# A change to a kernel

A Trainium2 kernel in raw Bass. Each change is traced through the code before it is run; then its result is given, and at the end why.

## The inputs

From the reference program:

~~~python
D_MODEL = 1024
BATCH = 1
SEQ = 256
DEPTH = 2
HEAD_DIM = 64
GROUP_W = D_MODEL // 4
MIX_W = 4 * GROUP_W
DIFF_HEADS = GROUP_W // HEAD_DIM
DIFF_QK_DIM = HEAD_DIM // 2
CONV_W = GROUP_W
CONV_KERNEL = 31
GMLP_HEADS = GROUP_W // HEAD_DIM
GMLP_W = GROUP_W
CHUNK = 128
FOX_HEADS = GROUP_W // HEAD_DIM
FOX_W = GROUP_W
D_FF = ((8 * D_MODEL // 3 + 127) // 128) * 128
Q_BLOCK = 128
N_MOD = 9
EPS = 1e-6
NEG_INF = -1e30
DIFF_Q0 = 0
DIFF_K0 = DIFF_Q0 + DIFF_HEADS * 2 * DIFF_QK_DIM
DIFF_V0 = DIFF_K0 + DIFF_HEADS * 2 * DIFF_QK_DIM
CONV0 = DIFF_V0 + DIFF_HEADS * HEAD_DIM
GMLP0 = CONV0 + 2 * CONV_W
FOX_Q0 = GMLP0 + 2 * GMLP_W
FOX_K0 = FOX_Q0 + FOX_W
FOX_V0 = FOX_K0 + FOX_W
FOX_F0 = FOX_V0 + FOX_W
IN_COLS = FOX_F0 + FOX_HEADS
HG_HEADS = 4
HG_DK = 128
HG_DV = 128
HG_WIDTH = HG_HEADS * HG_DK
HG_CHUNK = 64
AT_HEADS = 8
AT_KV_HEADS = 2
AT_HEAD_DIM = 64
AT_WIDTH = AT_HEADS * AT_HEAD_DIM
AT_KV_WIDTH = AT_KV_HEADS * AT_HEAD_DIM
WINDOW = 128
ATT_BLOCK = 128
def setup_inputs(seed=0):
    out = dict(first_inputs(seed))
    for name, value in second_inputs(seed + 1).items():
        if name != "x":
            out[name + "_2"] = value
    return out
def setup_inputs(seed=0):
    import zlib
    import numpy as np
    out = dict(_drawn_inputs(seed))
    spreads = {}
    factors = {'diff_qk_g': 5.321,
     'diff_out_g': 3.071,
     'conv_b': 4.621,
     'conv_norm_g': 3.65,
     'conv_norm_b': 8.0,
     'gmlp_norm_g': 7.01,
     'gmlp_norm_b': 8.0,
     'fox_qk_g': 8.0}
    for name, (base, spread) in spreads.items():
        noise = np.random.default_rng([zlib.crc32(name.encode()), seed]).standard_normal(out[name].shape)
        drawn = base * np.exp(spread * noise) if base else spread * noise
        out[name] = __import__('jax').numpy.asarray(drawn.astype(out[name].dtype))
    for name, factor in factors.items():
        out[name] = (out[name] * factor).astype(out[name].dtype)
    return out
~~~

## The kernel

This version passes the check below. Parts that the changes do not touch are left out, as marked.

~~~python
import math
from contextlib import ExitStack
import concourse.bass as bass
from concourse import mybir
ALU = mybir.AluOpType
ACT = mybir.ActivationFunctionType
AX = mybir.AxisListType
F32 = mybir.dt.float32
F32R = mybir.dt.float32r
BF16 = mybir.dt.bfloat16
I32 = mybir.dt.int32
U8 = mybir.dt.uint8
P = 128
# ... lines 14 to 29 left out
class Steps:
    def __init__(self, eng, sem):
        self.eng, self.sem, self.k = eng, sem, 0
    def __call__(self, ins):
        ins.then_inc(self.sem, 1)
        self.k += 1
        self.eng.wait_ge(self.sem, self.k)
def program(nc, x, c, ada_w, ada_b, norm_g, ffn1_w_in, ffn1_w_out, ffn2_w_in, ffn2_w_out, w_in, w_out,
# ... lines 38 to 42 left out
    S = x.shape[1]
# ... lines 44 to 56 left out
    with ExitStack() as ctx:
# ... lines 58 to 76 left out
        ident = sb("ident", [P, P])
# ... lines 78 to 83 left out
        ones_row = sb("ones_row", [P, P])
# ... lines 85 to 113 left out
        nrm = side[:, 2560:3328].rearrange("p (a b) -> p a b", a=3)
        xs = u8[:, :].rearrange("p (a d) -> p a d", a=2)
        hid32 = u8[:, 0:512].rearrange("p (a f) -> p a f", a=2)
        prod = sq8[:, 0:512].rearrange("p (a f) -> p a f", a=2)
        rtmp = sq8[:, 0:1024].rearrange("p (f d) -> p f d", f=2)
        junk = sq8[:, 1024:2048].rearrange("p (f d) -> p f d", f=2)
        sig = sq8[:, 1536:2048].rearrange("p (a f) -> p a f", a=2)
        lasth, lastl = xh[:, 0:4, P:2 * P], xl[:, 0:4, P:2 * P]
        class Carve:
            def __init__(self):
                self.at = 0
            def __call__(self, *shape):
                n = 1
                for s in shape:
                    n *= s
                ap = arena[:, self.at:self.at + n]
                self.at += n
                assert self.at <= ARENA, self.at
                if len(shape) == 2:
                    ap = ap.rearrange("p (a b) -> p a b", a=shape[0])
                if len(shape) == 3:
                    ap = ap.rearrange("p (a b c) -> p a b c", a=shape[0], b=shape[1])
                return ap
        c1 = Carve()
        acc = c1(3072)
        adam = c1(2, 1024)
# ... lines 140 to 147 stand in the diff
        accg = arena[:, 9216:10240]
        adag = arena[:, 5120:6144]
        T0 = 3072 + 2048 + 5632
        wsn = arena[:, T0:T0 + 1024].rearrange("p (a b) -> p a b", a=8)
        lraw = arena[:, T0 + 1024:T0 + 1280].rearrange("p (a b) -> p a b", a=8)
        lprod = arena[:, T0 + 1280:T0 + 1408].rearrange("p (a b) -> p a b", a=4)
        craw, csig, cs = (arena[0:4 * KC, T0 + i * P:T0 + i * P + P] for i in range(3))
        x0 = sq8[:, 0:1024].rearrange("p (c t) -> p c t", c=KC // 2)
        tri = nrm[:, 0, 0:P]
        stage = arena[:, T0 + 1792:T0 + 2048].rearrange("p (a b) -> p a b", a=2)
        c2 = Carve()
        HQ, HG, HF, HK = c2(4, S), c2(4, S), c2(4, S), c2(4, S)
        HC = c2(4, S)
        HV = c2(2, 512)
        AQ = c2(4, S)
        AK = c2(S)
        AV = c2(2, P)
        GA = c2(16, S)
        AT = c2(12, P)
        wmask = c2(384)
        dist = c2(384)
        iot2 = arena[:, 0:384].bitcast(I32)
        S1 = u8[:, 0:1536].rearrange("p (h k) -> p h k", h=4)
        PT1 = sq8[:, 0:1536]
# ... lines 172 to 176 left out
        def sem(name):
            return ctx.enter_context(nc.semaphore(name))
        raw_loaded = [sem(f"raw_loaded{i}") for i in range(3)]
        hi_done, lo_done, unit_used = sem("hi_done"), sem("lo_done"), sem("unit_used")
        x_loaded, c_loaded, out_stored = sem("x_loaded"), sem("c_loaded"), sem("out_stored")
        stage_loaded, smalls_loaded = sem("stage_loaded"), sem("smalls_loaded")
        ada0_loaded = [sem(f"ada0_loaded{i}") for i in range(6)]
        ada0_used = sem("ada0_used")
        adag_loaded, adag_used = sem("adag_loaded"), sem("adag_used")
        adam_loaded = [sem(f"adam_loaded{i}") for i in range(2)]
        adam_used = sem("adam_used")
        acc_zeroed, acc_init, accg_init = sem("acc_zeroed"), sem("acc_init"), sem("accg_init")
        mod_summed, mod_read = sem("mod_summed"), sem("mod_read")
        gate0_summed, gate0_read = sem("gate0_summed"), sem("gate0_read")
        gain_loaded, gate_loaded = sem("gain_loaded"), sem("gate_loaded")
        consts_ready, consts2_ready, dconsts_ready = sem("consts_ready"), sem("consts2_ready"), sem("dconsts_ready")
        ones_ready = sem("ones_ready")
        setup_turned, setup_kept = sem("setup_turned"), sem("setup_kept")
        cond_made, cond_turned, root0_made = sem("cond_made"), sem("cond_turned"), sem("root0_made")
        cond_ready, ada0_summed, late_loaded = sem("cond_ready"), sem("ada0_summed"), sem("late_loaded")
        x0_made = [sem("x0_made0"), sem("x0_made1")]
        dve_step, pe_step, act_step, pool_step = sem("dve_step"), sem("pe_step"), sem("act_step"), sem("pool_step")
        sp_waited, pool_waited, dve_waited = sem("sp_waited"), sem("pool_waited"), sem("dve_waited")
        act_setup = sem("act_setup")
        acc_done, h_ready, sq_ready, ysq_ready = sem("acc_done"), sem("h_ready"), sem("sq_ready"), sem("ysq_ready")
        xs_ready, xt_done, xh_ready, x_ready = sem("xs_ready"), sem("xt_done"), sem("xh_ready"), sem("x_ready")
        rest_done, minus_ready, r_ready = sem("rest_done"), sem("minus_ready"), sem("r_ready")
        gu_ready, sig_ready = sem("gu_ready"), sem("sig_ready")
# ... lines 205 to 210 stand in the diff
        mix_names = ("convsig", "conv_in", "conv_done", "foxqk_sq", "foxqk_r", "foxqk", "diffqk_sq", "diffqk",
                     "fx", "fl", "foxcum", "scores", "scores_read", "nmax", "probs", "pnorm", "pturned", "pt",
                     "pv", "outh", "o", "gu_sq", "gu_t", "gu_e", "gu", "lnv", "lny", "gv", "gmix", "dout_sq",
                     "gmixed", "cmean", "cvar_sq", "cexp", "cy", "dout", "craw",
                     "sq", "convsum", "habs", "hroot", "lam", "sigm", "silu", "hz", "hz1", "hz2", "hz3", "hz4", "ld", "le", "lx", "lmm", "sunk", "esink",
                     "hpv", "hsq", "gates", "branch", "mixed", "mixh", "hcum", "taken", "hgs", "hfin", "att_read")
        s = {n: sem(n) for n in mix_names}
        def cols8(w, l, at, n=256):
            return w.rearrange("l (c p) n -> l p c n", p=P)[l, :, :, at:at + n]
        def half4(w, l, half, at):
            v = w.rearrange("l (h c p) n -> (l h) p c n", c=4, p=P)
            return v[2 * l + half:2 * l + half + 1, :, :, bass.ds(at, 256)].rearrange("l p c n -> p (l c) n")
        def rows2(w, l, g, n):
            v = w.rearrange("l (g f p) n -> (l g) p f n", f=2, p=P)
            return v[bass.ds(l * n + g, 1)].rearrange("l p f n -> p (l f) n")
        def cols4(w, l, at):
            return w.rearrange("l (c p) n -> l p c n", p=P)[l, :, :, at:at + 512]
        def as8(t, j):
            return t[:, j, :].rearrange("p (c n) -> p c n", c=8)
        def as2(t, j):
            return t[:, j, :].rearrange("p (f n) -> p f n", f=2)
        def as4(t, j):
            return t[:, j, :].rearrange("p (c n) -> p c n", c=4)
        class Layer:
# ... lines 235 to 240 left out
            def turn(self, k, i=0):
                return self.u0 // 3 + k // 3 + i
            def sub(self, j):
                return self.n0 + j
            def ffn(self, j):
                return 2 * (2 * self.b + self.l) + j // 2
            def event(self, e):
                return (LAYERS * EVENTS[0] if self.b else 0) + self.l * EVENTS[self.b] + e
        def layers():
            return [Layer(blk, l) for blk in range(2) for l in range(LAYERS)]
        def parts(blk):
            k = 0
            for j, kind in enumerate(PARTS):
                yield kind, j, k
                k += UNITS[(kind, blk)]
        LAST = [L.unit(k0 + UNITS[(kind, L.b)] - 1) for L in layers() for kind, _, k0 in parts(L.b)]
        def acc_ready(eng, n, a, f):
            if a and f:
                eng.wait_ge(unit_used, LAST[n] + 4)
            else:
                eng.wait_ge(acc_done, 3 * n + 2 * a + f + 1)
        ON_PE = (2, 4, 5)
        def before0(i, pe):
            return sum((k in ON_PE) == pe for k in range(i))
# ... lines 265 to 270 stand in the diff
            return (6, 2)[a] if n in (1, 4) else ACC + 2 * a
        def sumb(m):
            return 1 if m in (2, 5) else MB
        def unit_form(L, k):
            return "F" if L.b == 0 and k == FFN_UNITS + 3 else "T"
        def rows(a, pattern):
            return a.rearrange(pattern, p=P)
        stage_rows = [
            (stage[0:4, 0, :], rows(conv_b, "l (c p) -> (l c) p")),
            (stage[4:8, 0, :], rows(conv_norm_g, "l (c p) -> (l c) p")),
            (stage[8:12, 0, :], rows(conv_norm_b, "l (c p) -> (l c) p")),
            (stage[12:20, 0, :], rows(hgrn_lower_bounds_2, "l (h p) -> (l h) p")),
            (stage[20:22, 0, :], hgrn_head_gain_2)]
        for l in range(LAYERS):
            for g in range(TAPGROUPS):
                n, at = min(4, CONVK - 4 * g), 64 * l + 8 * g
                stage_rows.append((stage[at:at + 8, 1, 0:32 * n].rearrange("p (j c) -> p j c", j=n),
                                   conv_w[l, 4 * g:4 * g + n].rearrange("j (x c) -> x j c", c=32)))
        STAGES, STAGE_ROWS = len(stage_rows), (22, P)
        CB, CG, CN, HLB, HGN, CW = 0, 4, 8, 12, 20, P
        def everywhere(a, n=P):
            return a.partition_broadcast(n)
        lates = [(foxg[64 * r:64 * r + 64, :], fox_qk_g.rearrange("l t d -> d (l t)")) for r in range(2)]
        lates += [(diffg[32 * r:32 * r + 32, :], diff_qk_g.rearrange("l t d -> d (l t)")) for r in range(4)]
# ... lines 295 to 316 left out
        def _(sp):
# ... lines 318 to 321 left out
            def load(L, k, pieces, i=0):
                sp.wait_ge(lo_done, L.unit(k, i) + 1)
                sp.sem_inc(sp_waited, 1)
# ... lines 325 to 342 left out
            def setup_loads(part):
                if part < 0:
                    sp.wait_ge(consts_ready, 1)
                    sp.sem_inc(sp_waited, 1)
# ... lines 347 to 355 left out
            for L in layers():
                for kind, j, k0 in parts(L.b):
                    n, l = L.sub(j), L.l
                    m = n + 1 if n < 5 else 0
                    if kind == "ffn":
# ... lines 361 to 371 left out
                        def tile_of(two, odd, t):
                            q = 3 * odd + t
                            sp.wait_ge(adam_used, ADAM[m] + 6 * two + (q + 1))
                            sp.sem_inc(sp_waited, 1)
# ... lines 376 to 379 left out
                        def group(i, two=None, odd=0):
# ... lines 381 to 396 left out
                            if n in GATED and two is not None:
                                sp.wait_ge(adag_used, 2 * two + (KC * GATED.index(n) + odd + 1))
                                sp.sem_inc(sp_waited, 1)
# ... lines 400 to 416 left out
                    def tiles(i):
                        first = {3: 0, 4: 2, 6: 4, 8: 6, 9: 8, 10: 10, 11: 12, 12: 14}
                        for q in range(first[i], first[i] + 2) if i in first else ():
                            sp.wait_ge(adam_used, ADAM[m] + q + 1)
                            sp.sem_inc(sp_waited, 1)
# ... lines 422 to 453 left out
            for a in range(2):
                for f in range(2):
                    sp.wait_ge(h_ready, 4 * (SUBS - 1) + 2 * a + f + 1)
                    sp.sem_inc(sp_waited, 1)
# ... lines 458 to 495 left out
        def _(pe):
# ... lines 497 to 510 left out
            pe.transpose(ps[:, 0, 0:4 * KC], cs[:, :], ident[0:4 * KC, 0:4 * KC]).then_inc(cond_turned, 1)
            def mod_columns(f):
                return [(4 * j + q, 1024 * j + 512 * f + P * q) for j in range(2) for q in range(4)]
            def mod_direct(i):
                f, k = divmod(i, KC)
                pe.wait_ge(ada0_loaded[i % 6], 16 * (i // 6 + 1))
                for at in range(KC):
                    w = adaf[:, i % 6, at // 4, P * (at % 4):P * (at % 4) + P]
                    ins = pe.matmul(ps[:, 6 + f, at:at + 1], w, condT[:, 0, k:k + 1],
                                    start=(at == 0 and i == 2), stop=False, skip_group_check=True)
# ... lines 521 to 525 left out
            for a in range(2):
                pe.wait_ge(xs_ready, 2 * a + 2)
                for kc in range(KC):
                    ins = pe.transpose(turned0(kc)[:, a * P:a * P + P], xs[:, a, kc * P:kc * P + P], ident[:, :])
# ... lines 530 to 533 left out
            def mod_sums(f):
                pe.wait_ge(ada0_used, before0(KC * f + KC, False))
                for at, col in mod_columns(f):
                    ins = pe.matmul(ps[:, 6 + f, at:at + 1], acc[:, col:col + P], ones_col[:, 0:1], start=(f == 1 and at == 0),
                                    stop=True, skip_group_check=True)
# ... lines 539 to 560 left out
            def turn_setup(part):
                if part == 0:
                    pe.wait_ge(stage_loaded, STAGES * 16)
                    pe.wait_ge(smalls_loaded, SMALLS * 16)
                    for t, n in enumerate(STAGE_ROWS):
                        ins = pe.transpose(ps[:, HT, t * P:t * P + n], stage[0:n, t, :], ident[0:n, 0:n])
                else:
                    for i in range(4):
                        ins = pe.transpose(ps[:, (HT, MB)[part - 1], i * P:i * P + P], wsn[:, 4 * part - 4 + i, :],
                                           ident[:, :])
                ins.then_inc(setup_turned, 1)
            def modulation(m, q):
# ... lines 573 to 575 left out
                pe.matmul(ps[:, sumb(m), :], ones_row[:, :], acc[:, 512 * q:512 * q + 512], start=True,
                          stop=True).then_inc(mod_summed, 1)
            def gate0(n, q):
# ... lines 579 to 585 left out
                pe.matmul(ps[:, MB, :], ones_row[:, :], accg[:, 512 * q:512 * q + 512], start=True,
                          stop=True).then_inc(gate0_summed, 1)
            def turn_x(n, a, f):
# ... lines 589 to 591 left out
                for q in range(4):
                    ins = pe.matmul(ps[:, XT + f, q * P:q * P + P],
                                    xs[:, a, 512 * f + q * P:512 * f + q * P + P], ident[:, :], is_transpose=True,
                                    start=(q == 0), stop=True, skip_group_check=True)
                ins.then_inc(xt_done, 1)
            def rest_x(n, a, f):
                pe.wait_ge(xh_ready, 4 * n + 2 * a + f + 1)
                pe.matmul(ps[:, XT + f, :], minus[:, :], xh[:, 4 * f:4 * f + 4, a * P:a * P + P], start=False, stop=True,
                          skip_group_check=True).then_inc(rest_done, 1)
            def ffn(L, n, j, k0):
# ... lines 602 to 624 left out
                def turn_last(a):
                    pe.wait_ge(h32_ready, 2 * (g0 + GROUPS - 1) + a + 1)
                    for f in range(2):
                        ins = pe.transpose(ps[:, HT + a, f * P:f * P + P],
                                           hid32[:, a, f * P:f * P + P], ident[:, :])
                    ins.then_inc(tail_turned, 1)
                def turn_hid(g):
                    pe.wait_ge(h32_ready, 2 * (g0 + g) + 2)
                    for f in range(2):
                        for a in range(2):
                            ins = pe.transpose(ps[:, HT, f * S + a * P:f * S + a * P + P],
                                               hid32[:, a, f * P:f * P + P], ident[:, :])
                    ins.then_inc(ht_done, 1)
                def down(k, a, fs=(0, 1)):
                    wh, wl = as2(whi, k % 3), as2(wlo, k % 3)
                    t = slice(a * P, a * P + P)
                    for f in fs:
                        ah, al = hidh[:, f, t], hidl[:, f, t]
                        for b in range(2):
                            ins = tok3(ps[:, ACC + 2 * a + b, :], ah, al,
                                       wh[:, f, 512 * b:512 * b + 512], wl[:, f, 512 * b:512 * b + 512],
                                       skip_group_check=True)
                    return ins
                def down_last(k, a):
                    wh, wl = as2(whi, k % 3), as2(wlo, k % 3)
                    for b in range(2):
                        for f in range(2):
                            ins = tok3(ps[:, ACC + 2 * a + b, :], lasth[:, 2 * a + f, :], lastl[:, 2 * a + f, :],
                                       wh[:, f, 512 * b:512 * b + 512], wl[:, f, 512 * b:512 * b + 512],
                                       skip_group_check=True)
# ... lines 655 to 657 left out
                def zero_sums():
                    for b in range(4):
                        pe.matmul(ps[:, ACC + b, :], zerow[:, :], zerow[:, 0:1].to_broadcast([P, 512]), start=True,
                                  stop=True, skip_group_check=True)
# ... lines 662 to 683 left out
                def group(i, k, g, sums=None, last=False):
# ... lines 685 to 703 left out
                    if last:
# ... lines 705 to 746 left out
                down(k, 1).then_inc(unit_used, 1)
                pe.wait_ge(tail_hid, 2 * L.ffn(j) + 2)
                down_last(k + 1, 1).then_inc(unit_used, 1)
            def scores(L, st, q, k, base, width, gates=False):
                out_of = [lambda h: sc0[:, h, :], lambda h: sc1[:, h, :]]
                if gates:
                    for b in range(3):
                        ins = pe.matmul(ps[:, 2 + b, :], zerow[:, :], zerow[:, 0:1].to_broadcast([P, 512]), start=True, stop=True,
                                        skip_group_check=True)
                    st(ins)
                last = None
                for r0 in sorted({base(h)[0] for h in range(4)}):
                    if last is not None:
                        st(last)
                    for h in range(4):
                        if base(h)[0] != r0:
                            continue
                        ch = base(h)[1]
                        for qb in range(2):
                            last = pe.matmul(out_of[qb](h), q[r0:r0 + width, ch, qb * P:qb * P + P],
                                             k(r0, width, ch)[:, 0:P * (qb + 1)], start=not gates, stop=True,
                                             skip_group_check=gates)
                if gates:
                    st(last)
# ... lines 771 to 780 stand in the diff
                for h in range(4):
                    for b in range(3):
                        ins = pe.transpose(turned[:, (3 * h + b) * P:(3 * h + b + 1) * P],
                                           probs[:, h, b * P:b * P + P], ident[:, :])
                ins.then_inc(s["pturned"], 1)
            def values(L, t, v, pt, place):
                pe.wait_ge(s["pt"], seq(L, TURNS, t + 1))
                for h in range(4):
                    o = place(h)
                    pe.matmul(o, v(h, 0), pt[:, h * 384:h * 384 + 256], start=True, stop=False)
                    ins = pe.matmul(o[:, P:S], v(h, 1), pt[:, h * 384 + 256:h * 384 + 384], start=False, stop=True)
                ins.then_inc(s["pv"], 1)
            def head_stat(L, e, q, m, src, dst):
                pe.wait_ge(s["sq"], seq(L, SQS, q + 1))
                for b in range(len(dst)):
                    ins = pe.matmul(dst[b], m[:, :], src[:, b * 512:b * 512 + 512], start=True, stop=True)
                ins.then_inc(ms_ready, 1)
            def token_unit(n, k0, i, a):
                wh, wl = as8(whi, (k0 + i) % 3), as8(wlo, (k0 + i) % 3)
                for kc in range(KC):
                    if i == 0 and kc % 4 == 0:
                        pe.wait_ge(x_ready, 4 * n + 2 * a + kc // 4 + 1)
                    ins = mm3(ps[:, i % 2, a * S:a * S + S], xh[:, kc, a * P:a * P + P], xl[:, kc, a * P:a * P + P],
                              wh[:, kc, :], wl[:, kc, :], start=(kc == 0), stop=(kc == KC - 1))
# ... lines 805 to 841 left out
            def mix1(L, n, j, k0):
# ... lines 843 to 898 left out
                def project(u, a):
# ... lines 900 to 904 left out
                    for b in range(2):
                        for f in range(2):
                            c = (2 * u + f + 4) % KC
                            ins = tok3(ps[:, ACC + 2 * a + b, :], xh[:, c, t], xl[:, c, t],
                                       wh[:, f, 512 * b:512 * b + 512], wl[:, f, 512 * b:512 * b + 512],
                                       start=(u == 0 and f == 0), stop=(u == 3 and f == 1), skip_group_check=True)
# ... lines 911 to 961 left out
            def mix0(L, n, j, k0):
# ... lines 963 to 975 left out
                def convolve():
                    pe.wait_ge(taps_ready, l + 1)
                    pe.wait_ge(s["gmixed"], l + 1)
                    pe.wait_ge(conv_spread, 256 * (l + 1))
                    half = TAPGROUPS // 2
                    for ch in range(2):
                        for g in range(TAPGROUPS):
                            w = tap_weights(m)[g // half]
                            for i in range(4):
                                ins = pe.matmul(ps[32 * i:32 * i + 32, PVB, ch * S:ch * S + S], w[:, g % half, ch, i, :],
                                                spread[:, i, ch, 4 * g:4 * g + S], start=(g == 0),
                                                stop=(g == TAPGROUPS - 1), skip_group_check=True,
                                                tile_position=(0, 32 * i))
                    ins.then_inc(s["convsum"], 1)
# ... lines 990 to 993 left out
                def project(e, a):
# ... lines 995 to 998 left out
                    for b in range(2):
                        for f in range(2):
                            ins = tok3(ps[:, accb(n, a) + b, :], xh[:, 2 * u + f, t], xl[:, 2 * u + f, t],
                                       wh[:, f, 512 * b:512 * b + 512], wl[:, f, 512 * b:512 * b + 512],
                                       start=(e == 0 and f == 0), stop=(e == 3 and f == 1), skip_group_check=True)
                        if e == 3 and not (a and b):
                            ins.then_inc(acc_done, 1)
                    return ins
                first_units(L, n, k0)
                z(2)
                z(3)
                z(4)
                z(5)
                pe.wait_ge(s["gv"], l + 1)
                v = zt["gv"].rearrange("p (b e) -> p b e", b=2)
                for h_ in range(4):
                    for b in range(2):
                        col = (h_ // 2) * S + b * P
                        ins = pe.matmul(ps[64 * (h_ % 2):64 * (h_ % 2) + 64, PVB, col:col + P],
                                        v[:, b, 64 * h_:64 * h_ + 64], wsT[:, 4 * l + h_, :], start=True, stop=True)
                ins.then_inc(s["gmix"], 1)
                head_stat(L, 0, 0, blk32, sq8, [ps[:, 6, :], ps[:, 7, :]])
                z(6)
                z(7)
                diff_scores(0)
# ... lines 1024 to 1032 stand in the diff
                cx, csq = halves("ca"), halves("cg")
                pe.wait_ge(z_copied[0], l * NZ[0] + 11)
                pe.wait_ge(s["conv_done"], 2 * l + 2)
                for ch in range(2):
                    ins = pe.matmul(ps[:, 0, 0:S], ones_d[:, :], cx[:, ch, :], start=(ch == 0), stop=(ch == 1))
                ins.then_inc(s["cmean"], 1)
                head_stat(L, 2, 2, blk64, u8[:, 1536:2048], [ps[:, 6, :]])
                pe.wait_ge(s["foxcum"], l + 1)
                fq, fk = halves("fq"), halves("fk")
                scores(L, st, fq, lambda r, w, c: fk[r:r + w, c, :], lambda h: (64 * (h % 2), h // 2), 64, True)
                pe.wait_ge(s["sq"], seq(L, SQS, 4))
                for ch in range(2):
                    ins = pe.matmul(ps[:, 0, S:2 * S], ones_d[:, :], csq[:, ch, :], start=(ch == 0), stop=(ch == 1))
                ins.then_inc(ms_ready, 1)
                pe.wait_ge(s["o"], seq(L, OUTS, 2))
                project(0, 0)
                project(1, 0)
                turn(L, 1, S1)
                modulation(m, 0)
                attend(1, "fv", PVB)
                project(0, 1).then_inc(unit_used, 1)
                modulation(m, 1)
                project(1, 1).then_inc(unit_used, 1)
                modulation(m, 2)
# ... lines 1057 to 1067 left out
        def _(act):
# ... lines 1069 to 1085 left out
            def setup_exps():
                act.wait_ge(s["lam"], 1)
                act.activation(lamb[:, 4:8], lamb[:, 0:4], ACT.Exp)
                act.activation(lbt[:, 2:4, :], lbt[:, 0:2, :], ACT.Exp).then_inc(act_setup, 1)
            def setup_log():
                act.wait_ge(s["lam"], 2)
# ... lines 1092 to 1304 left out
            def softmax(L, a, tile, sink=False):
                act.wait_ge(s["nmax"], seq(L, ROUNDS, a + 1))
                for qb in range(2):
                    for h in range(4):
                        seg = tile[:, h, P:3 * P] if qb else tile[:, h, 0:P]
                        c = 4 * qb + h
# ... lines 1311 to 1439 left out
            def mix0(L, n, j, k0):
# ... lines 1441 to 1511 left out
                rs(st, L.event(3), nrm[:, 0, :], ps[:, 0, S:2 * S])
# ... lines 1513 to 1515 left out
                act.wait_ge(s["cy"], 2 * l + 1)
                act.activation(zt["cg"], zt["ca"], ACT.Sigmoid).then_inc(s["cexp"], 1)
                act.wait_ge(s["cy"], 2 * l + 2)
# ... lines 1519 to 1534 left out
        def _(dve):
            tt, ts, stt = dve.tensor_tensor, dve.tensor_scalar, dve.scalar_tensor_tensor
# ... lines 1537 to 1541 left out
            dve.memset(ones_row[:, :], 1.0)
# ... lines 1543 to 1553 left out
            def root(w, low, high, eps):
                m, y, t = w[:, 0:1], w[:, 1:2], w[:, 2:3]
                st(stt(m, low, ROOT_W * eps, high, ALU.add, ALU.add))
                st(ts(y.bitcast(I32), m.bitcast(I32), -0.5, ROOT_MAGIC, ALU.mult, ALU.add))
# ... lines 1558 to 1564 left out
            ts(minus[:, :], ident[:, :], -1.0, None, ALU.mult).then_inc(minus_ready, 1)
            def ada_first(i):
# ... lines 1567 to 1569 left out
                if i in (0, KC):
                    ts(o, adaf[:, i % 6], condT[:, 0, k:k + 1], None, ALU.mult).then_inc(ada0_used, 1)
# ... lines 1572 to 1574 left out
            def first_roots():
# ... lines 1576 to 1579 left out
                st(ts(y.bitcast(I32), m.bitcast(I32), -0.5, ROOT_MAGIC, ALU.mult, ALU.add))
# ... lines 1581 to 1587 left out
                dve.sem_inc(root0_made, 1)
# ... lines 1589 to 1597 left out
                tt(xl[:, o, :], x0[:, 2 * hh:2 * hh + 2, :], xh[:, o, :].bitcast(F32),
                   ALU.subtract).then_inc(x_ready, 1)
            dve.wait_ge(act_setup, 1)
            tt(cs[0:KC, :], csig[0:KC, :], craw[0:KC, :], ALU.mult).then_inc(cond_made, 1)
            dve.wait_ge(cond_turned, 1)
            st(dve.tensor_copy(condT[:, :, :].rearrange("p i k -> p (i k)"), ps[:, 0, 0:4 * KC]))
            dve.sem_inc(cond_ready, 1)
            ada_first(0)
            first_roots()
            for i in (1, 3):
                ada_first(i)
            def setup_sums():
                dve.wait_ge(smalls_loaded, SMALLS * 16)
                dve.wait_ge(setup_kept, 1)
                lv = lraw[:, :, :].rearrange("p (a b) d -> p a b d", b=2)
                b0, b1 = prm[:, HLB:HLB + 4], prm[:, HLB + 4:HLB + 8]
                tt(lprod[:, :, :], lv[:, :, 0, :], lv[:, :, 1, :], ALU.mult)
                st(tt(tap_eye, ident[:, 0:32], ident[:, 32:64], ALU.add))
                st(tt(tap_eye, tap_eye, ident[:, 64:96], ALU.add))
                tt(tap_eye, tap_eye, ident[:, 96:128], ALU.add).then_inc(tap_select, 1)
                ts(prm[:, CG:CG + 4], prm[:, CG:CG + 4], ROOT_SCALE, None, ALU.mult)
                ts(prm[:, HGN:HGN + 2], prm[:, HGN:HGN + 2], ROOT_SCALE, None, ALU.mult)
                st(tt(lbt[:, 4, :], b0, b1, ALU.max))
# ... lines 1621 to 1628 stand in the diff
                for l in range(LAYERS):
                    st(tt(lamb[:, 8 + l:9 + l], lamb[:, 4 + 2 * l:5 + 2 * l], lamb[:, 5 + 2 * l:6 + 2 * l], ALU.subtract))
                    st(ts(lamb[:, 8 + l:9 + l], lamb[:, 8 + l:9 + l], LAM_INIT[l], None, ALU.add))
            def setup_logs():
                dve.wait_ge(act_setup, 3)
                tt(la[:, 1, :], lbt[:, 1, :], lbt[:, 5, :], ALU.subtract)
                tt(l1[:, 1, :], lbt[:, 0, :], lbt[:, 5, :], ALU.subtract).then_inc(dconsts_ready, 1)
            def level_masks(part):
                gt, xi = nrm[:, 1, 0:P], nrm[:, 2, 0:P].bitcast(I32)
                xf, ge = nrm[:, 2, P:2 * P], nrm[:, 1, P:2 * P]
                if part == 0:
                    dve.wait_ge(consts2_ready, 1)
                    ts(gt, dist[:, 0:P], 0.0, None, ALU.is_lt)
                    st(tt(xi, iot2[:, 0:P], iot2[:, P:2 * P], ALU.bitwise_xor))
                    st(dve.tensor_copy(xf, xi))
                    st(ts(hmask[:, 0, :], xf, 0.0, None, ALU.is_equal))
                    st(tt(xf, xf, gt, ALU.mult))
                for n in ((1,), (2, 3, 4), (5, 6, 7))[part]:
                    b = 1 << (n - 1)
                    st(ts(ge, xf, float(b), None, ALU.is_ge))
                    st(stt(hmask[:, n, :], xf, float(2 * b), ge, ALU.is_lt, ALU.mult))
            def lo(L, k, i=0):
                dve.wait_ge(hi_done, L.unit(k, i) + 1)
# ... lines 1652 to 1726 left out
            def token_root(n, a):
                norm_root(n, a)
                dve.sem_inc(r_ready, 1)
# ... lines 1730 to 1793 left out
            def ffn(L, n, j, k0):
# ... lines 1795 to 1883 left out
                if n == 0:
                    dve.wait_ge(setup_kept, 3)
                    tt(wsT[:, :, :], wsT[:, :, :], tri.unsqueeze(1).to_broadcast([P, 8, P]), ALU.mult)
                    dve.wait_ge(late_loaded, LATES * 16)
                    for l in range(LAYERS):
                        ts(dog[:, l:l + 1], dog[:, l:l + 1], ROOT_SCALE * (1.0 - LAM_INIT[l]), None, ALU.mult)
                        ts(foxg[:, 2 * l:2 * l + 1], foxg[:, 2 * l:2 * l + 1], ROOT_SCALE * 0.125, None, ALU.mult)
                        ts(foxg[:, 2 * l + 1:2 * l + 2], foxg[:, 2 * l + 1:2 * l + 2], ROOT_SCALE, None, ALU.mult)
                    ts(diffg[:, :], diffg[:, :], ROOT_SCALE, None, ALU.mult)
            def copied(L, i):
                dve.wait_ge(z_copied[L.b], L.l * NZ[L.b] + i + 1)
            def logits(L, st, a, tile, mask, scale, g=None):
                dve.wait_ge(s["scores"], seq(L, ROUNDS, a + 1))
                if g is None:
# ... lines 1898 to 1905 left out
                    ts(nmx[:, :], mx[:, :], -1.0, None, ALU.mult).then_inc(s["nmax"], 1)
                    return
                stt(tile[:, :, 0:P], sc0, scale, mask[:, 0:P].unsqueeze(1).to_broadcast([P, 4, P]), ALU.mult, ALU.add)
                stt(tile[:, :, P:3 * P], sc1, scale, mask[:, P:3 * P].unsqueeze(1).to_broadcast([P, 4, 2 * P]),
# ... lines 1910 to 1916 left out
                sk = sinkb[:, bass.ds(L.l * 8 + 4 * g, 4)].unsqueeze(1).to_broadcast([P, 2, 4])
# ... lines 1918 to 1920 left out
                ts(nmx[:, :], mx[:, :], -1.0, None, ALU.mult).then_inc(s["nmax"], 1)
# ... lines 1922 to 1926 left out
            def scaled(tile):
                r = rsum[:, :]
                return [(tile[:, :, a:b], r[:, c:c + 4].unsqueeze(2).to_broadcast([P, 4, b - a]))
                        for a, b, c in ((0, P, 0), (P, 3 * P, 4))]
            def rest_out(L, n, c0, c1, src):
                dve.wait_ge(s["outh"], seq(L, OUTS, n))
                tt(xl[:, c0:c1, :].rearrange("p c t -> p (c t)"), src,
                   xh[:, c0:c1, :].bitcast(F32).rearrange("p c t -> p (c t)"), ALU.subtract).then_inc(s["o"], 1)
            def take(L, n):
# ... lines 1936 to 1939 left out
                else:
                    dve.sem_inc(dve_waited, 1)
                    dve.copy_predicated(AT[:, 0:8, :], hmask[:, n:n + 1, :].to_broadcast([P, 8, P]),
                                        stat2.rearrange("p (a t) -> p a t", a=8)).then_inc(s["taken"], 1)
            def mix1(L, n, j, k0):
# ... lines 1945 to 1951 left out
                def spans(n):
# ... lines 1953 to 1956 left out
                    tt(e[:, :, 0:w], hc[:, :, 0:w], hc[:, :, b - 1:b].to_broadcast([P, 1024 // (2 * b), w]),
# ... lines 1958 to 2005 left out
                for h in range(4):
                    seg = slice(h * S, h * S + S)
                    ts(HF[:, h, :], u8h[1][:, seg], l1[:, l, h:h + 1], la[:, l, h:h + 1], ALU.add, ALU.max)
                    ins = ts(sq8h[0][:, seg], u8h[1][:, seg], l1[:, l, h:h + 1], la[:, l, h:h + 1], ALU.add,
# ... lines 2010 to 2016 left out
                for b in range(8):
                    seg = slice((b % 2) * P, (b % 2) * P + P)
                    dve.tensor_tensor_scan(HC[:, b // 2, seg], ones_row[:, :], HF[:, b // 2, seg], 0.0, ALU.mult, ALU.add)
                dve.wait_ge(s["hz2"], l + 1)
                dve.sem_inc(dve_waited, 1)
# ... lines 2022 to 2099 left out
            def mix0(L, n, j, k0):
                l, m = L.l, n + 1
                ca2 = zt["ca"].rearrange("p (c t) -> p c t", c=2)
                def tiles(first, last):
                    for q in range(first, last):
# ... lines 2105 to 2126 left out
                dve.sem_inc(dve_waited, 1)
                for b in range(2):
                    ins = dve.bn_aggr(lnmv[:, b, :], lnst[:, b, :])
                st(ins)
                lo(L, k0 + 5)
                copied(L, zi["f"])
                f, w = zt["f"][0:4, 0:S], zt["f"][0:4, S:2 * S]
                ts(f, f, fb[0:4, l:l + 1], None, ALU.add).then_inc(s["fx"], 1)
                mm, y, tmp = (lnr[:, i, :] for i in range(3))
                st(ts(mm, lnmv[:, :, 1], EPS, ROOT_W, ALU.add, ALU.mult))
                st(ts(y.bitcast(I32), mm.bitcast(I32), -0.5, ROOT_MAGIC, ALU.mult, ALU.add))
                st(tt(tmp, y, y, ALU.mult))
                st(tt(tmp, tmp, mm, ALU.mult))
                st(stt(y, tmp, -1.5 * ROOT_S, y, ALU.add, ALU.mult))
                st(tt(tmp, y, y, ALU.mult))
                st(tt(tmp, tmp, mm, ALU.mult))
                st(stt(tmp, tmp, -2.5 / ROOT_S ** 4, tmp, ALU.add, ALU.mult))
                st(stt(y, tmp, 1.875 / ROOT_S, y, ALU.add, ALU.mult))
                for b in range(2):
                    ins = ts(v[:, b, :], v[:, b, :], lnmv[:, b, 0:1], y[:, b:b + 1], ALU.subtract, ALU.mult)
                st(ins)
                st(tt(v, v, ngb[:, 0, l:l + 1, :].to_broadcast([P, 2, 256]), ALU.mult))
                tt(v, v, ngb[:, 1, l:l + 1, :].to_broadcast([P, 2, 256]), ALU.add).then_inc(s["gv"], 1)
                lo(L, k0 + 6)
                tiles(4, 6)
# ... lines 2152 to 2162 stand in the diff
                for b in range(2):
                    ins = tt(tg[:, :, b, :], mg[:, :, b, :], bsb[:, l, :, :], ALU.add)
                ins.then_inc(s["gmixed"], 1)
                head_norm(0, sq8h[1], diffg, ("dq", "dk"), "diffqk")
                lo(L, k0 + 8)
                tiles(6, 8)
                copied(L, zi["cg"])
                dve.memset(ypad[:, :, 0:CONVK - 1], 0.0)
                dve.memset(ypad[:, :, CONVK - 1 + S:PADDED], 0.0)
                tt(ypad[:, :, CONVK - 1:CONVK - 1 + S], ca2, zt["cg"].rearrange("p (c t) -> p c t", c=2),
                   ALU.mult).then_inc(s["conv_in"], 1)
                lo(L, k0 + 9)
                logits(L, st, 0, S0, amask, 32 ** -0.5)
                tiles(8, 10)
                lo(L, k0 + 10)
                sums_of(L, st, 0)
                (a, ra), (b, rb) = scaled(S0)
                tt(a, a, ra, ALU.mult)
                st(tt(b, b, rb, ALU.mult))
                logits(L, st, 1, S1, amask, 32 ** -0.5)
                tiles(10, 12)
                lo(L, k0 + 11)
                sums_of(L, st, 1)
                st(ts(rsum[:, :], rsum[:, :], lamb[:, l + 8:l + 9], -1.0, ALU.mult, ALU.mult))
                for h in range(4):
                    for c, keys in ((h, slice(0, P)), (4 + h, slice(P, 3 * P))):
                        ins = stt(S0[:, h, keys], S1[:, h, keys], rsum[:, c:c + 1], S0[:, h, keys], ALU.mult, ALU.add)
# ... lines 2190 to 2200 left out
                mean = ps[:, 0, 0:S].unsqueeze(1).to_broadcast([P, 2, S])
# ... lines 2202 to 2214 left out
                newton(st, L.event(3), ps[:, 0, S:2 * S], nrm[:, 0, :], nrm[:, 1, :], nrm[:, 2, :])
                st(tt(ca2, ca2, nrm[:, 2, :].unsqueeze(1).to_broadcast([P, 2, S]), ALU.mult))
                for ch in range(2):
                    ins = ts(ca2[:, ch, :], ca2[:, ch, :], prm[:, CG + 2 * l + ch:CG + 2 * l + ch + 1],
                             prm[:, CN + 2 * l + ch:CN + 2 * l + ch + 1], ALU.mult, ALU.add)
                ins.then_inc(s["cy"], 1)
                lo(L, k0 + 13)
                dve.wait_ge(s["cexp"], l + 1)
                tt(zt["ca"], zt["ca"], zt["cg"], ALU.mult).then_inc(s["cy"], 1)
# ... lines 2224 to 2238 left out
        def _(pool):
            st = Steps(pool, pool_step)
            def until(sem_, value):
                pool.wait_ge(sem_, value)
                pool.sem_inc(pool_waited, 1)
            st(pool.memset(ident[:, :], 0.0))
            st(pool.affine_select(out=ident[:, :], in_=ident[:, :], compare_op=ALU.not_equal, fill=1.0, base=0,
# ... lines 2246 to 2253 left out
                                  channel_multiplier=-1))
            pool.drain().then_inc(consts_ready, 1)
            st(pool.memset(accg, 0.0))
            pool.dma_start(accg[0:1, :], ada_b[0:1, 2048:3072]).then_inc(accg_init, 16)
            def start_sums(n):
                m = n + 1
                pool.wait_ge(mod_summed, SUMS[m])
                w = 2048 if m in (2, 5) else 3072
                st(pool.memset(acc[:, 0:w], 0.0))
                pool.dma_start(acc[0:1, 0:w], ada_b[m // 3:m // 3 + 1, 3072 * (m % 3):3072 * (m % 3) + w]
                               ).then_inc(acc_init, 16)
            def next_gain(n):
                until(xs_ready, 4 * n + 4)
                m = n + 1
                b, l, j = m // 6, (m // 3) % 2, m % 3
                src = norm_gains_2[l, 2 * j:2 * j + 1] if b else norm_g[l, j:j + 1]
                pool.dma_start(gain[:, :], src.rearrange("o d -> (o d)").partition_broadcast(P)
                               ).then_inc(gain_loaded, 16)
                if b:
                    pool.dma_start(gate[:, m % 2, :],
                                   norm_gains_2[l, 2 * j + 1:2 * j + 2].rearrange("o d -> (o d)").partition_broadcast(P)
                                   ).then_inc(gate_loaded, 16)
            def tap_operands(n, l):
# ... lines 2277 to 2282 stand in the diff
                                             tap_eye.unsqueeze(1).to_broadcast([P, 32, 32]),
                                             prm[:, at:at + 32].unsqueeze(2).to_broadcast([P, 32, 32]), ALU.mult)
                ins.then_inc(taps_ready, 1)
            def spread_rows(l):
                pool.wait_ge(s["conv_in"], l + 1)
                until(s["scores"], l * ROUNDS[0] + 2)
                for j in range(4):
                    for i in range(4):
                        pool.dma_start(spread[32 * j:32 * j + 32, i], ypad[32 * i:32 * i + 32, :, j:j + SPREAD]
                                       ).then_inc(conv_spread, 16)
            def late_consts():
                st(pool.memset(wmask[:, :], 0.0))
                for at in (0, 2 * P):
                    st(pool.affine_select(out=wmask[:, at:at + P], in_=wmask[:, at:at + P], compare_op=ALU.is_ge,
                                          fill=NEG, base=0, pattern=[[-1, P]], channel_multiplier=1))
                st(pool.affine_select(out=wmask[:, P:2 * P], in_=wmask[:, P:2 * P], compare_op=ALU.is_gt, fill=NEG,
                                      base=0, pattern=[[1, P]], channel_multiplier=-1))
                st(pool.iota(iot2[:, 0:P], pattern=[[-1, P]], base=0, channel_multiplier=1))
                st(pool.iota(iot2[:, P:3 * P], pattern=[[-1, 2 * P]], base=P, channel_multiplier=1))
                st(pool.tensor_copy(dist[:, :], iot2[:, 0:3 * P]))
                st(pool.iota(iot2[:, 0:P], pattern=[[0, P]], base=0, channel_multiplier=1))
                st(pool.iota(iot2[:, P:2 * P], pattern=[[1, P]], base=0, channel_multiplier=0))
                pool.drain().then_inc(consts2_ready, 1)
# ... lines 2306 to 2339 left out
~~~

## The check

Each version is built for the chip and then run in the instruction-level simulator with its race detector on. The run must end, and the outputs must be finite and agree with the reference within bounds. A version can fail by a data race, a semaphore race, a deadlock, NaN or inf, wrong values, a read of memory that it has not written, or a refusal by the build. The simulator fills memory that was never written with NaN and refuses most reads of bytes that still belong to an earlier tile.

## Change 1, to the kernel above

~~~diff
--- before.py
+++ after.py
@@ -140,8 +140,8 @@
         Z = c1(11, 512)
         ypad = c1(2, PADDED)
         S0 = c1(4, 384)
-        gcum = c1(2, S)
-        sel = c1(4, P)
+        cum_right = c1(4, S)
+        cum_left = nrm[:, 2, :]
         c1.at = ARENA - 1024
         wsT = c1(8, P)
         adaf = arena[:, 3072:9216].rearrange("p (i t n) -> p i t n", i=6, t=2)
@@ -205,6 +205,7 @@
         prod_ready, h32_ready = sem("prod_ready"), sem("h32_ready")
         ht_done, hidh_ready, hid_ready = sem("ht_done"), sem("hidh_ready"), sem("hid_ready")
         tail_turned, tail_hidh, tail_hid = sem("tail_turned"), sem("tail_hidh"), sem("tail_hid")
+        gate_rows = sem("gate_rows")
         tap_select, taps_ready, conv_spread = sem("tap_select"), sem("taps_ready"), sem("conv_spread")
         ms_ready, y_ready = sem("ms_ready"), sem("y_ready")
         z_copied = [sem("z_copied0"), sem("z_copied1")]
@@ -265,6 +266,7 @@
         def tap_weights(m):
             return [t.rearrange("p (g c i o) -> p g c i o", g=TAPGROUPS // 2, c=2, i=4)
                     for t in (gate[:, m % 2, :], acc[:, 2048:3072])]
+        GATEROWS = 36
         tap_eye = prm[:, 32:64]
         gu_tmp = nrm[:, 0:2, :].rearrange("p a b -> p (a b)")
         def accb(n, a):
@@ -771,10 +773,8 @@
                     for h in range(4):
                         for qb in range(2):
                             o, keys = out_of[qb](h), P * (qb + 1)
-                            pe.matmul(o, gcum[0:4, 0, qb * P:qb * P + P], sel[0:4, h, 0:1].to_broadcast([4, keys]), start=False,
-                                      stop=True, skip_group_check=True)
-                            last = pe.matmul(o, sel[0:4, h, 0:P], gcum[0:4, 1, 0:keys], start=False, stop=True,
-                                             skip_group_check=True)
+                            last = pe.matmul(o, cum_left[0:GATEROWS, qb * P:qb * P + P], cum_right[0:GATEROWS, h, 0:keys],
+                                             start=False, stop=True, skip_group_check=True)
                 last.then_inc(s["scores"], 1)
             def turn(L, t, probs):
                 pe.wait_ge(s["pnorm"], seq(L, TURNS, t + 1))
@@ -1024,9 +1024,9 @@
                 z(8)
                 diff_scores(1)
                 z(9)
-                convolve()
                 head_stat(L, 1, 1, blk64, sq8, [ps[:, 6, :], ps[:, 7, :]])
                 z(10)
+                convolve()
                 turn(L, 0, S0)
                 pe.wait_ge(s["foxqk"], l + 1)
                 attend(0, "dv", 7)
@@ -1621,8 +1621,8 @@
                 dve.tensor_reduce(lamb[:, 0:4], lprod[:, :, :], AX.X, ALU.add)
                 tt(lbt[:, 0, :], b0, lbt[:, 4, :], ALU.subtract)
                 tt(lbt[:, 1, :], b1, lbt[:, 4, :], ALU.subtract).then_inc(s["lam"], 1)
-                tt(sel[0:4, :, :], ident[0:4, 0:4].unsqueeze(2).to_broadcast([4, 4, P]),
-                   ident[0:4, 0:4].unsqueeze(2).to_broadcast([4, 4, P]), ALU.mult)
+                st(dve.memset(cum_right[0:GATEROWS, :, :], 0.0))
+                dve.tensor_copy(cum_right[0:4, :, :], ident[0:4, 0:4].unsqueeze(2).to_broadcast([4, 4, S]))
             def setup_bounds():
                 dve.wait_ge(act_setup, 2)
                 tt(lbt[:, 4, :], lbt[:, 2, :], lbt[:, 3, :], ALU.add).then_inc(s["lam"], 1)
@@ -2152,11 +2152,13 @@
                 lo(L, k0 + 7)
                 dve.wait_ge(s["fl"], l + 1)
                 st(stt(f, f, 0.0, w, ALU.min, ALU.subtract))
-                dve.tensor_tensor_scan(gcum[0:4, 0, 0:P], ones_row[0:4, :], f[:, 0:P], 0.0, ALU.mult, ALU.add)
+                dve.wait_ge(gate_rows, l + 1)
+                dve.tensor_tensor_scan(cum_left[0:4, 0:P], ones_row[0:4, :], f[:, 0:P], 0.0, ALU.mult, ALU.add)
                 st(dve.drain())
-                st(dve.tensor_tensor_scan(gcum[0:4, 0, P:S], ones_row[0:4, :], f[:, P:S], gcum[0:4, 0, P - 1:P],
+                st(dve.tensor_tensor_scan(cum_left[0:4, P:S], ones_row[0:4, :], f[:, P:S], cum_left[0:4, P - 1:P],
                                           ALU.mult, ALU.add))
-                ts(gcum[0:4, 1, :], gcum[0:4, 0, :], -1.0, None, ALU.mult).then_inc(s["foxcum"], 1)
+                stt(cum_right[32:36, :, :], cum_left[0:4, :].unsqueeze(1).to_broadcast([4, 4, S]), -1.0,
+                    ident[0:4, 0:4].unsqueeze(2).to_broadcast([4, 4, S]), ALU.mult, ALU.mult).then_inc(s["foxcum"], 1)
                 dve.wait_ge(s["gmix"], l + 1)
                 tg = zt["gv"].rearrange("p (c b t) -> p c b t", c=2, b=2)
                 mg = ps[:, PVB, :].rearrange("p (c b t) -> p c b t", c=2, b=2)
@@ -2277,6 +2279,12 @@
                 pool.wait_ge(setup_kept, 1)
                 pool.wait_ge(tap_select, 1)
                 pool.wait_ge(h_ready, 4 * n)
+                if l:
+                    pool.wait_ge(s["cy"], 2 * l)
+                else:
+                    pool.wait_ge(s["lam"], 1)
+                st(pool.memset(cum_left[0:GATEROWS, :], 0.0))
+                pool.memset(cum_left[32:36, :], 1.0).then_inc(gate_rows, 1)
                 for half, o in enumerate(tap_weights(n + 1)):
                     at = CW + 64 * l + 32 * half
                     ins = pool.tensor_tensor(o.rearrange("p g c i o -> p (g c i) o"),
~~~

### Trace

1. The hunks, in order.
- Carve c1: `gcum` (2×256) and `sel` (4×128) become `cum_right` (4×256) in the arena, and `cum_left` aliases `nrm[:, 2, :]` in `side`.
- New semaphore `gate_rows`.
- New constant `GATEROWS = 36`.
- PE `scores`: two 4-row matmuls become one 36-row matmul from `cum_left[0:36]` and `cum_right[0:36, h]` into `sc0`/`sc1`.
- PE `mix0`: `convolve()` moves behind `head_stat(L, 1, ...)` and `z(10)`; it touches PVB, `taps_ready`, `gmixed`, `conv_spread` and `convsum`.
- DVE `setup_sums`: a memset of `cum_right[0:36]`, then an identity copy into rows 0:4.
- DVE `mix0`: a wait on `gate_rows`, scans into `cum_left[0:4]`, and an `stt` into `cum_right[32:36]` that increments `foxcum`.
- Pool `tap_operands`: waits on `cy` or `lam`, two memsets of `cum_left`, an increment of `gate_rows`.

2. Space. `gcum` plus `sel` took 512 + 512 = 1024 words, and `cum_right` takes 1024. The carve ends at the same offset.

3. Arithmetic. The output is `out[q,k] = Σ_r left[r,q]·right[r,h,k]`. Rows 0:4 give `cum[r,q]·δ(r,h) = cum[h,q]`. Rows 4:32 give 0·0, both sides written by memsets. Rows 32:36 give `1·(−cum[r,k]·δ(r,h)) = −cum[h,k]`. The sum `cum[h,q] − cum[h,k]` equals the old pair. For h=0, qb=0 the operands are [36,128] and [36,128]; for h=3, qb=1 they are columns 128:256 and keys 0:256. Both start at partition 0, in SBUF, as fp32. The values agree.

4. Operand legality of the new `stt`. Both inputs start at partition 0, so the NCC_IBIR297 comparison in the Trainium skill, "VectorE: DVE Perf Modes", finds equal starts, and the hang clause for inputs in different quadrants is not met. The output starts at partition 32, a quadrant boundary; that page's model of held instructions lists the output's start quadrant as a term of its own. Shapes are [4,4,256] throughout. The pool memsets start at 0 and 32 in SBUF, with `st` between the two overlapping writes.

5. First writers of `cum_right`. `st(dve.memset(...))` precedes the copy with a semaphore step, so that overlap is ordered. The copy carries no increment, but `setup_bounds` waits on `act_setup`, and later `st` steps on DVE complete before `foxcum`, which PE awaits in `pe.wait_ge(s["foxcum"], l + 1)`. For l=1, the rewrite of rows 32:36 comes after layer 0's `logits` waited on `scores`. Is the setup write wider than before? It now covers partitions 0:36 over all 1024 words, where `sel` covered partitions 0:4 over the last 512. The offset is T0 + 2·PADDED + 1536 = 12288 + 2·PADDED. `stage` sits at T0+1792 to T0+2048, or 12544 to 12800. `ypad` holds at least 30 + 256 = 286 columns, so the offset is at least 12860, past `stage`, `lprod` and `wsn`. No setup staging overlaps.

6. `gate_rows` counts. Pool adds 1 per layer and DVE waits for 1, then 2; one producer, one value per wait. The scan writes rows 0:4 after the second memset completes, which itself follows the stepped first one. Pool's waits: `cy` gets 2 increments per layer, so `cy >= 2` for l=1 is met in layer 0. `lam >= 1` comes from `setup_sums`, the same function that gives `tap_select`, already awaited. Neither depends on `gate_rows` of the same layer, so no cycle forms.

7. Other users of `nrm[:, 2, :]` before the pool memset. For l=1, `newton(st, L.event(3), ..., nrm[:, 2, :])` writes it and `st(tt(ca2, ca2, nrm[:, 2, :]...))` reads it before the first `cy` increment, and `cy >= 2` covers both. Layer 0's PE read of `cum_left` is another matter: `h_ready >= 4 * n` belongs to a later sublayer and lies after it through the DVE chain. For l=0, `lam >= 1` marks a DVE point in setup. `level_masks` uses `nrm[:, 2]` as `xi` and `xf`; its call sites are left out, though it waits on `consts2_ready` and serves the second block.

8. Does anything write `nrm[:, 2, :]` between the pool memsets and PE's read? The printed `newton` call at event 3 is one writer. Order on PE: `scores(L, st, fq, ..., True)` issues the reading matmuls, then `pe.wait_ge(s["sq"], seq(L, SQS, 4))`, then the matmuls into `ps[:, 0, S:2 * S]` with `then_inc(ms_ready, 1)`. `newton` reads that PSUM region for event 3, so it follows that increment, directly or through ACT's `rs`. The Trainium skill, "PSUM — Partial Sum Buffer", states that matmuls start and complete in program order, so the increment lies after the gate matmuls. That write is ordered behind the read.

9. The earlier events. `cum_left` must live from `tap_operands` (after `h_ready >= 4 * n`) until the fox scores. In that window DVE runs `head_norm(0, sq8h[1], diffg, ("dq", "dk"), "diffqk")`, printed just after the scans, and PE runs `head_stat` for events 0, 1 and 2 into `ps[:, 6]` and `ps[:, 7]`. Could `head_norm` use `nrm[:, 2]` as scratch? Its body is left out. Event 0 covers two banks, 1024 columns, while the whole of `nrm` holds 768 and one row 256, and the call passes `sq8h[1]` as its buffer. Event 2 covers 512 columns, wider than one row. The printed two-row alias `gu_tmp = nrm[:, 0:2, :]` stops short of row 2. Apart from the Pool memsets and the scans, no printed line writes row 2 in the window.

10. The moved `convolve`. It keeps its three waits: `taps_ready >= l+1`, `gmixed >= l+1`, `conv_spread >= 256(l+1)`, which matches 16 DMAs × 16. `spread_rows` needs `conv_in` and `scores >= l·ROUNDS[0] + 2`, both produced before the old position. Moving later keeps those satisfied.
What loses a wait? `head_stat(L, 1)` and `z(10)` no longer sit behind these three waits. `head_stat` retains `pe.wait_ge(s["sq"], ...)` and writes banks 6 and 7, not by name PVB; `z(9)` and `diff_scores(1)` already preceded the waits. The body of `z` is left out, so the guard on its PSUM half is not printed.
Does a cycle appear? `convolve` now needs `head_stat(L, 1)` to pass `sq >= seq(L, SQS, 2)` first. That square is of fox q and k, which come from `z` units, not from `convsum`. ACT's order there is left out.
Does a later writer overtake it? `acc[:, 2048:3072]` holds tap weights; `start_sums` uses w = 2048 for m = 2 and 5, the values in `mix0` with n = 1 and 4, and the writes behind `tiles(..)` are not printed. `turn(L, 0, S0)` and `attend` still follow on PE, and PVB's next writer, `attend(1, "fv", PVB)`, keeps its place after `convolve`.

11. Weighing. The sums, the space, the semaphore counts and the printed orderings all close. What remains, ranked: a race or overwrite on `nrm[:, 2]` by an unprinted scratch user inside the window; a lost guard for `z(10)`; a refusal of the output at partition 32. None follows from a printed line. The riskiest new access is PE's read of `cum_left[0:36]` against `newton`'s write of the same row, closed by `ins.then_inc(ms_ready, 1)` issued after `scores`; the pool memset is closed by `pool.wait_ge(s["cy"], 2 * l)`. The forecast is a pass, with moderate confidence.

Verdict before the run: it passes the check (chance of passing: 62 in 100).

### Result

The version failed with a data race.

~~~text
RaceCondition: Serialization hazard (Pool instruction with Q7 core 0 writing SBUF partitions 32-47 then Pool instruction with Q7 core 2 writing SBUF partitions 32-47): the earlier instruction is Pool instruction #23 and engine Pool is only synchronized with Pool instructions through #22 when the current instruction issues; two Q7 cores both reading, or both writing, the same 16 SBUF partitions at the same time can corrupt data and hang the Pool engine (seen on trn2 hardware). Make the Pool engine wait for the earlier instruction's completion before it issues the current one.
Earlier instruction:
I-14539 :  PL Memset wait:S[pool_step]>=12 out=[dt.float32@side_set+109568:[[3328, 4], [1, 256]]] mode=Const constant=1065353216  update:S[gate_rows]++1
Current instruction:
I-14540 :  PL TensorTensor out=[dt.float32@gate_set:[[2048, 128], [1, 1024]]] in=[dt.float32@prm_set+32:[[256, 128], [0, 32], [1, 32]], dt.float32@prm_set+128:[[256, 128], [1, 32], [0, 32]]] op=AluOpType.mult 
~~~

## Trying a fix

The message names two adjacent Pool instructions. #23 is I-14539, the memset of `cum_left[32:36, :]` to 1.0 that increments `gate_rows`; I-14540 is the first `pool.tensor_tensor` of `tap_operands`, writing `gate`. Pool cores count in sixteens from the operand's start partition, so core 0 serves 32:36 in the memset, while core 2 serves partitions 32-47 in the 128-partition product. The wait `pool_step >= 12` belongs to the zero memset before it and covers Pool only through #22. The change added this memset with a semaphore that only DVE awaits. A repair can make Pool wait for the memset before the products, as the message asks. The wait belongs directly behind it, since `gate_rows` already signals its completion. The other printed Pool compute operands start at partition 0.

~~~diff
--- before.py
+++ after.py
@@ -2286,4 +2286,5 @@
                 st(pool.memset(cum_left[0:GATEROWS, :], 0.0))
                 pool.memset(cum_left[32:36, :], 1.0).then_inc(gate_rows, 1)
+                pool.wait_ge(gate_rows, l + 1)
                 for half, o in enumerate(tap_weights(n + 1)):
                     at = CW + 64 * l + 32 * half
~~~

Each layer adds one to `gate_rows`, so Pool's waits for 1 and 2 match its own completed memsets, and layer 1's increment is ordered after the first wait. Pool waits only for work it has already issued, so no cycle is added, and DVE's wait is unchanged. The remaining risk is a second fault hidden by this early stop: left-out scratch use of `nrm[:, 2, :]`, or something around the moved `convolve()`. A pass is more likely than not. Chance of passing: 77 in 100.

The patched version passed the check.

The run confirms that Pool's own wait on `gate_rows` removes the race and that the counts in both layers hold; the patched version was not run on a chip. It cures the fault, since Pool now waits for the second memset before the products. It gives up only the overlap of that memset with the first product. The moved `convolve()` passed with the rest and was not tested alone. No other printed place needs the same wait.

## Why change 1 failed

The deciding rule is that two different Q7 cores must not both write, or both read, the same 16 partitions at once, even in disjoint tensors. Here both write, one into `side` and one into `gate`. The Trainium skill, "GPSIMD Engine Reference", says that consecutive Pool instructions are no barrier between cores. Before the change only `wait_ge` lines are printed just before the `tensor_tensor`, and no Pool write there started above partition 0. The message reports corruption and hangs seen on trn2; no chip run of this kernel is shown.

The trace in hindsight. Step 4 looked only backwards: "with `st` between the two overlapping writes". Step 6 followed `gate_rows` to DVE alone. No step visited the instruction after the second memset, although the hunk prints it. The skill's warning about unsynchronised Q7 cores, together with a write starting at partition 32, marked the pair for a check.

Step 11's "the printed orderings all close" was therefore false, and its choice of PE's read of `cum_left[0:36]` as the riskiest new access missed the second Pool memset. Its three residual risks (scratch use of `nrm[:, 2]`, the guard for `z(10)`, the output at partition 32) all stand unchanged in the patched version, which passed the check. The counts 1024, 12288, 12544 to 12800, 12860 and 256 recount correctly. Step 5's copy and step 7's layer-0 read were closed partly on lines that are left out.

To carry over. When a change adds a Pool compute instruction on a partition slice that starts above 0, check the Pool instructions before and after it that no wait separates from it. If two of them both write, or both read, the same 16-partition group through different Q7 cores, even in different tensors, Pool must be made to wait for the earlier one to complete before it issues the later; another engine's wait for its increment does not by itself do that.
